# A change to a kernel

A Trainium2 kernel in raw Bass. Each change is traced through the code before it is run; then its result is given, and at the end why.

## The inputs

From the reference program:

~~~python
D_MODEL = 1024
BATCH = 1
SEQ = 128
DEPTH = 2
DEC_BATCH = 1
DEC_SEQ = 256
PAST_LEN = 128
GRID_W = 64
HA = 4
DHA = 64
A_W = HA * 2 * DHA
POOL_WINDOWS = (2, 4, 8, 16)
POOL_G = 4
POOL_GC = 128
POOL_W = POOL_G * POOL_GC
HC = 8
KVC = 2
REPC = HC // KVC
DHC = 64
WINDOW = 128
C_W = HC * DHC
N_BRANCH = 3
BRANCH_W = 512
QBLK = 128
SPLITS = (A_W, A_W, A_W, POOL_W, C_W, KVC * DHC, KVC * DHC)
IN_W = sum(SPLITS)
ROPE_BASE = 10000.0
ROT_HALF = 32
D_FF = 2816
N_EXP = 8
TOP_K = 2
D_FF_E = 1408
N_DENSE = (DEPTH + 1) // 2
N_MOE = DEPTH // 2
EPS = 1e-6
NEG_INF = -1e30
kernel_name = "hybrid_diffusion_prefix_step"
F32 = jnp.float32
_drawn_inputs = setup_inputs
def setup_inputs(seed: int = 0) -> dict:
    key = jax.random.key(seed)
    ks = iter(jax.random.split(key, 40))
    def nrm(shape, scale=1.0):
        return jax.random.normal(next(ks), shape, F32) * scale
    def gain(shape):
        return 1.0 + nrm(shape, 0.05)
    D = D_MODEL
    return {
        "x_prompt": nrm((BATCH, SEQ, D)),
        "x_sample": nrm((DEC_BATCH, DEC_SEQ, D)),
        "cache_diff_k": nrm((DEC_BATCH, DEPTH, PAST_LEN, HA, 2, DHA)),
        "cache_diff_v": nrm((DEC_BATCH, DEPTH, PAST_LEN, HA, 2 * DHA)),
        "cache_win_k": nrm((DEC_BATCH, DEPTH, PAST_LEN, KVC, DHC)),
        "cache_win_v": nrm((DEC_BATCH, DEPTH, PAST_LEN, KVC, DHC)),
        "c": nrm((DEC_BATCH, D)),
        "c_ctx": nrm((D,)),
        "w_ada": nrm((DEPTH, D, 6 * D), 0.5 * D ** -0.5),
        "b_ada": nrm((DEPTH, 6 * D), 0.01),
        "norm1_g": gain((DEPTH, D)),
        "norm2_g": gain((DEPTH, D)),
        "w_in": nrm((DEPTH, D, IN_W), D ** -0.5),
        "w_gate": nrm((DEPTH, D, N_BRANCH * D), D ** -0.5),
        "lam_p": nrm((DEPTH, 4, DHA), 0.1),
        "subln_g": gain((DEPTH, 2 * DHA)),
        "w_pool": nrm((DEPTH, POOL_G, POOL_GC, POOL_GC), POOL_GC ** -0.5),
        "pool_scale": gain((DEPTH, POOL_W)),
        "sink": nrm((DEPTH, HC), 0.5),
        "w_branch": nrm((DEPTH, N_BRANCH, BRANCH_W, D), BRANCH_W ** -0.5),
        "w_out": nrm((DEPTH, D, D), D ** -0.5),
        "w_ff_gate": nrm((N_DENSE, D, D_FF), D ** -0.5),
        "w_ff_up": nrm((N_DENSE, D, D_FF), D ** -0.5),
        "w_ff_down": nrm((N_DENSE, D_FF, D), D_FF ** -0.5),
        "w_router": nrm((N_MOE, D, N_EXP), D ** -0.5),
        "w_ex_gate": nrm((N_MOE, N_EXP, D, D_FF_E), D ** -0.5),
        "w_ex_up": nrm((N_MOE, N_EXP, D, D_FF_E), D ** -0.5),
        "w_ex_down": nrm((N_MOE, N_EXP, D_FF_E, D), D_FF_E ** -0.5),
        "final_g": gain((D,)),
    }
def setup_inputs(seed=0):
    import zlib
    import numpy as np
    out = dict(_drawn_inputs(seed))
    spreads = {}
    factors = {'cache_win_k': 3.122,
     'cache_win_v': 3.073,
     'b_ada': 2.898,
     'subln_g': 4.454,
     'pool_scale': 4.079,
     'sink': 22.681,
     'norm2_g': 2.674}
    for name, (base, spread) in spreads.items():
        noise = np.random.default_rng([zlib.crc32(name.encode()), seed]).standard_normal(out[name].shape)
        drawn = base * np.exp(spread * noise) if base else spread * noise
        out[name] = __import__('jax').numpy.asarray(drawn.astype(out[name].dtype))
    for name, factor in factors.items():
        out[name] = (out[name] * factor).astype(out[name].dtype)
    return out
~~~

## The kernel

This version passes the check below. Parts that the changes do not touch are left out, as marked.

~~~python
import math
from contextlib import ExitStack
import numpy as np
import concourse.bass as bass
from concourse import mybir
F32 = mybir.dt.float32
F32R = mybir.dt.float32r
ALU = mybir.AluOpType
ACT = mybir.ActivationFunctionType
X = mybir.AxisListType.X
P = 128
D = 1024
KD = D // P
DEPTH = 2
BLK = 3
# ... lines 16 to 29 left out
N_EXP = 8
# ... lines 31 to 103 left out
    before = (q[:, None] < q[None, :]).astype(np.float32)
# ... lines 105 to 111 left out
SLOT_COLS = 2 * P + BLK
def prefix_step_kernel(nc, a, outs, const):
    y_prompt, y_sample, new_dk, new_dv, new_wk, new_wv = outs
    ctx = ExitStack()
    with ctx:
# ... lines 117 to 169 left out
        posx = place("posx", [BLK, N_EXP])
# ... lines 171 to 176 left out
        fin = place("fin", [2, BLK])
# ... lines 178 to 226 left out
        gat = at("gat", T, oraw_at + 4096, shape=[BLK, P])
# ... lines 228 to 233 left out
        slotc = at("slotc", SLOT_COLS, slotc_at)
# ... lines 235 to 250 left out
        ps = ctx.enter_context(nc.psum_tensor("ps", [P, 8, 512], F32))
# ... lines 252 to 287 left out
        h2_tr, h2_ev, h2_out, slotc_in, pos_mm = sem("h2_tr"), sem("h2_ev"), sem("h2_out"), sem("slotc_in"), sem("pos_mm")
        x2_tr, x2_ev, g2_tr, g2_ready = sem("x2_tr"), sem("x2_ev"), sem("g2_tr"), sem("g2_ready")
        g2_out, rows_in, rt_rows, lrow_ready = sem("g2_out"), sem("rows_in"), sem("rt_rows"), sem("lrow_ready")
        pos_ready, gat_ready, idx_mm, idx_ready = sem("pos_ready"), sem("gat_ready"), sem("idx_mm"), sem("idx_ready")
# ... lines 292 to 294 left out
        esil_done, val_done, ht_done, ehh_done = sem("esil_done"), sem("val_done"), sem("ht_done"), sem("ehh_done")
        ehid_done, ya_ev, yv_ev, yd_out = sem("ehid_done"), sem("ya_ev"), sem("yv_ev"), sem("yd_out")
# ... lines 297 to 513 left out
        def _(pool):
# ... lines 515 to 544 left out
            pool.dma_start(slotc[:, :], const[:, C_SLOT:C_SLOT + SLOT_COLS]).then_inc(slotc_in, 16)
# ... lines 546 to 558 left out
            def store(q):
                pool.wait_ge(ya_ev, q + 2)
                pool.wait_ge(yv_ev, q + 2)
# ... lines 562 to 582 left out
        def _(pe):
# ... lines 584 to 909 left out
                        n = gate_slot(l, o, half, j)
                        if o == 0 or half or j:
                            pe.wait_ge(lo_done, split_count(n + 1))
                        if i and j == 0:
                            pe.wait_ge(gate_evac, 2 * i)
                        if o == half == 0:
                            pe.wait_ge(win_evac, evac_turn(l, V_A, 2) if j == 0 else evac_turn(l, U_B, 0))
                        if o and half == 0 and j == 0:
                            pe.wait_ge(e_done, 24 * l + 12 * o)
                        wide(l, n, slot(n, KD), (hhi, hlo))
                    n = branch_slot(l, o, half)
                    pe.wait_ge(lo_done, split_count(n + 1))
                    pe.wait_ge(o_ready, 3 * l + o + 1)
                    if o:
                        pe.wait_ge(ada_read, ada_turn(2 * l + o + 1))
                    if half:
                        pe.wait_ge(merge_done, i)
                    w = slot(n, 4)
                    for q in range(4):
                        if q == 2 and half and o < 2:
                            pe.wait_ge(gate_evac, 12 * l + 4 * (o + 1))
                            if o == 1:
                                pe.wait_ge(sinks_set, l + 1)
                            scores(l, o, 0)
                            scores(l, o, 1)
                        for k in range(4):
                            mm = mm3(ps[:, 4 + q, 0:T], [y[:, k, q * P:(q + 1) * P] for y in w],
                                     [y[:, k, :] for y in (ohi, olo)], k == 0, k == 3)
                    mm.then_inc(mm_done, 1)
            def out_projection(l):
                pe.wait_ge(merged_ready, 2 * l + 1)
                pe.wait_ge(gate_evac, 12 * (l + 1))
                first = [out_slot(l, j) for j in range(2)]
                for half in range(2):
                    pe.wait_ge(merged_ready, 2 * l + half + 1)
                    for n in first:
                        if half == 0:
                            pe.wait_ge(lo_done, split_count(n + 1))
                        w = slot(n, KD)
                        for j in range(2):
                            for k in range(4 * half, 4 * half + 4):
                                mm = mm3(ps[:, 2 * gate_pair(l, n) + j, 0:T], [y[:, k, j * P:(j + 1) * P] for y in w],
                                         [y[:, k, :] for y in (hhi, hlo)], k == 0, k == KD - 1)
                            if half:
                                mm.then_inc((half_done, mm_done)[j], 1)
                for j in range(2, 4):
                    n = out_slot(l, j)
                    if l == 1 and j == 2:
                        pe.wait_ge(merge_done, 6 * DEPTH)
                        for v in range(2):
                            mm = pe.transpose(ps[0:KD, 7, v * P:(v + 1) * P], mods[:, 1, G2:G2 + KD, v], ident)
                        mm.then_inc(g2_tr, 1)
                    pe.wait_ge(lo_done, split_count(n + 1))
                    pe.wait_ge(res_done, 8 * l + 2 * (j - 1))
                    wide(l, n, slot(n, KD), (hhi, hlo))
            def router():
                pe.wait_ge(wrout_in, 16)
                for k in range(KD):
                    if k % 2 == 0:
                        pe.wait_ge(chain_m, 8 * 3 + k + 2)
                        pe.wait_ge(mod_done, 4 * 3 + k // 2 + 1)
                    g = 32 * (k % 4)
                    mm = pe.matmul(ps[g:g + 32, 7, 0:T], wrout[:, k, :], macc[:, k, :], start=(k < 4), stop=(k >= 4),
                                   tile_position=(0, g))
                mm.then_inc(rt_rows, 1)
                pe.wait_ge(lrow_ready, 1)
                for b in range(BLK):
                    mm = pe.matmul(ps[:, 7, T + b * N_EXP:T + (b + 1) * N_EXP], lrow[:, b * P:(b + 1) * P], pick[:, 0:N_EXP],
                                   start=True, stop=True)
                mm.then_inc(rt_done, 1)
                for b in range(BLK):
                    pe.wait_ge(x2_ev, b + 1)
                    for k in range(KD):
                        mm = pe.transpose(ps[:, 2 * b + k // 4, (k % 4) * P:(k % 4 + 1) * P],
                                          macc[:, k, b * P:(b + 1) * P], ident)
                    mm.then_inc(h2_tr, 1)
                pe.wait_ge(sel_ready, 1)
                pe.wait_ge(slotc_in, 16)
                pe.matmul(ps[:, 6, 0:32], slotc[:, 0:P], selz[:, 24:56], start=True, stop=False)
                for c in range(1, 4):
# ... lines 990 to 1006 stand in the diff
                for k in range(KD):
                    mm = pe.transpose(ps[:, 2 + k // 4, (k % 4) * P:(k % 4 + 1) * P], xrow[:, k * P:(k + 1) * P], ident)
                mm.then_inc(xg_tr, 1)
            def hidden_turned(c, q):
                pe.wait_ge(val_done, q * 3 + (c + 4))
                pe.wait_ge(ehid_done, q * 3 + (c + 2))
                for i in range(CHUNKS[c] // P):
                    mm = pe.transpose(ps[:, 6 + c % 2, i * P:(i + 1) * P], evalu[:, i * P:(i + 1) * P], ident)
                mm.then_inc(ht_done, 1)
            def expert_task(q, more):
                n0 = UNITS_AT[1]
                for s in range(E_GU):
                    c, which, kh = s // 4, s % 4 // 2, s % 2
                    if s < 2:
                        pe.wait_ge(xg_ready, 2 * q + s + 1)
                    pe.wait_ge(lo_done, q * E_UNIT + split_count(n0 + s + 1))
                    if s % 4 == 0 and c != 1:
                        pe.wait_ge(val_done, q * 3 + (3 if c == 0 else 4))
                    w = [x[:, s % RING, 0:E_USED[s]].rearrange("p (k c) -> p k c", k=4) for x in (whi, wlo)]
                    for k in range(4):
                        kk = 4 * kh + k
                        mm = mm3(ps[:, 2 * (c % 2) + which, 0:CHUNKS[c]], [y[:, kk, :] for y in (xgh, xgl)],
                                 [y[:, k, :] for y in w], kk == 0, kk == KD - 1)
                    mm.then_inc(mm_done, 1)
                    if s in (5, 9):
                        hidden_turned(s // 4 - 1, q)
                    if s == 4 and more:
                        slots_of(q + 2)
                for i, f in enumerate(E_DOWN):
                    s = E_GU + i
                    pe.wait_ge(lo_done, q * E_UNIT + split_count(n0 + s + 1))
                    if i == 0:
                        pe.wait_ge(ya_ev, q + 1)
                        pe.wait_ge(yv_ev, q + 1)
                    if i in (0, 2, 4):
                        pe.wait_ge(ehid_done, q * 3 + (i // 2 + 4))
                    w = [x[:, s % RING, 0:E_USED[s]].rearrange("p (k c) -> p k c", c=D) for x in (whi, wlo)]
                    for c, kf in enumerate(f):
                        for m in range(2):
                            mm = mm3(ps[:, 4 + m, :], [y[:, kf, :] for y in (ehh, ehl)],
                                     [y[:, c, m * 512:(m + 1) * 512] for y in w], kf == 0, kf == KF - 1)
                    mm.then_inc(mm_done, 1)
                    if i == 0 and more:
                        rows_turned(q * 16 + 16)
                    if i == 1:
                        hidden_turned(2, q)
# ... lines 1053 to 1059 stand in the diff
            def last_rows(q):
                def others(b, bank):
                    for m in range(2):
                        pe.matmul(ps[:, bank + m, :], ident, ymax[:, b, 512 * m:512 * m + 512], start=True, stop=False)
                def chosen(b, bank, first):
                    for m in range(2):
                        mm = pe.matmul(ps[:, bank + m, :], gat[:, b, :], ysb[:, 512 * m:512 * m + 512], start=first, stop=True)
                    mm.then_inc(rows_mm, 1)
                pe.wait_ge(others_sum, 1)
                others(1, 2)
                pe.wait_ge(choice_ready, 1)
                pe.wait_ge(ya_ev, q + 2)
                pe.wait_ge(yv_ev, q + 2)
                chosen(0, 0, True)
                chosen(1, 2, False)
                pe.wait_ge(others_sum, 2)
                others(2, 6)
                chosen(2, 6, False)
            def experts():
                first_rows()
                for q in range(N_EXP - 2):
                    expert_task(q, True)
                pe.wait_ge(pos_ready, 1)
                last = pe.value_load(tasks[0:1, NQ:NQ + 1], min_val=N_EXP - 1, max_val=MAX_TASKS - 1)
                with pe.Fori(N_EXP - 2, last) as q:
                    expert_task(q, True)
                expert_task(last, False)
                last_rows(last)
            def units():
                n0 = UNITS_AT[0]
                pe.wait_ge(res_done, 8)
                for u in range(N_HALF):
                    def column(s, ks):
                        w = [x[:, s % RING, :].rearrange("p (w k c) -> p w k c", w=2, k=KD) for x in (whi, wlo)]
                        for j in range(2):
                            for k in ks:
                                mm = mm3(ps[:, 2 * (s % 2) + j, 0:T], [y[:, j, k, :] for y in w],
                                         [y[:, k, :] for y in (hhi, hlo)], k == 0, k == KD - 1)
                        if KD - 1 in ks:
                            mm.then_inc(mm_done, 1)
                    def first_column(s, highs):
                        w = [x[:, s % RING, :].rearrange("p (w k c) -> p w k c", w=2, k=KD) for x in (whi, wlo)]
                        for j in range(2):
                            out = ps[:, 2 * (s % 2) + j, 0:T]
                            if highs:
                                pe.matmul(out, w[0][:, j, 0, :], hhi[:, 0, :], start=True, stop=False)
                                pe.matmul(out, w[1][:, j, 0, :], hhi[:, 0, :], start=False, stop=False)
                            else:
                                pe.matmul(out, w[0][:, j, 0, :], hlo[:, 0, :], start=False, stop=False)
                    pe.wait_ge(first_high, 1)
                    for s in range(2):
                        pe.wait_ge(lo_done, u * UNIT + split_count(n0 + s + 1))
                        pe.wait_ge(unit_done, u * 8 + 2 * (s + 1))
                        first_column(s, True)
                    pe.wait_ge(first_ready, 1)
                    for s in range(2):
                        first_column(s, False)
                    for p in range(4):
                        pe.wait_ge(h_ready, 4 + p + 1)
                        for s in range(2):
                            column(s, (2 * p, 2 * p + 1) if p else (1,))
                        if u == 0 and p == 1:
                            ada_end(GAP1)
                    for s in range(2, GU):
                        pe.wait_ge(lo_done, u * UNIT + split_count(n0 + s + 1))
                        pe.wait_ge(hid_done, u * GU + (s - 1))
                        column(s, range(KD))
                    for i, f in enumerate(DOWN):
                        s = GU + i
                        pe.wait_ge(lo_done, u * UNIT + split_count(n0 + s + 1))
                        w = [x[:, s % RING, 0:len(f) * D].rearrange("p (k c) -> p k c", c=D) for x in (whi, wlo)]
                        if i == 0:
                            pe.wait_ge(unit_done, u * 8 + 8)
                            pe.wait_ge(ada_read, ada_turn(GAP1))
                        pe.wait_ge(hid_done, u * GU + (f[-1] + 1))
                        if f[-1] < KF - 1:
                            for c, kf in enumerate(f):
                                for m in (4, 5, 6, 7, 2, 3, 0, 1) if kf == 0 else range(KD):
                                    if kf == 0 and m in (2, 0):
                                        pe.wait_ge(hid_done, u * GU + (GU - m // 2))
# ... lines 1140 to 1186 left out
        def _(act):
            copy = ACT.Copy
            def table(f):
                act.activation(fin[:, 1, 1:2], epsc[:, :], f)
# ... lines 1191 to 1440 left out
            def expert_task(q, more):
                n0 = UNITS_AT[1]
                for s in range(E_UNIT):
                    if s and (more or s + 2 < E_UNIT):
                        expert_hi(s + 2, q)
                    if s in (2, 6, 10):
                        c = s // 4
                        act.wait_ge(mm_done, q * E_UNIT + (n0 + s))
                        act.wait_ge(val_done, q * 3 + (c + 3))
# ... lines 1450 to 1459 left out
                    if s == E_UNIT - 3 and not more:
                        act.wait_ge(choice_tr, 1)
                        act.activation(gat[:, :, :].rearrange("p b c -> p (b c)"), ps[:, 7, 0:T], copy).then_inc(choice_ready, 1)
# ... lines 1463 to 1472 left out
            def experts():
                act.activation(fin[:, 1, 0:1], epsc[:, :], copy).then_inc(ya_ev, 1)
# ... lines 1475 to 1486 left out
                act.activation(fin[:, 1, 0:1], epsc[:, :], ACT.Sqrt)
                for b in range(BLK):
                    act.wait_ge(fin_x, b + 1)
                    act.activation(ysq[:, :], xtok2[:, b, :], ACT.Square, accum_out=fin[:, 0, b:b + 1]).then_inc(fin_sq, 1)
                    act.wait_ge(fin_sq, b + 1)
                    act.activation(fin[:, 1, b:b + 1], fin[:, 0, b:b + 1], ACT.Sqrt, scale=1.0 / D, bias=epsc[:, 0:1]
# ... lines 1493 to 1528 left out
            for l in range(DEPTH):
# ... lines 1530 to 1589 left out
                else:
# ... lines 1591 to 1593 left out
                    for b in range(BLK):
                        act.wait_ge(h2_tr, b + 1)
                        act.activation(h2tok[:, b, :], ps[:, 2 * b:2 * b + 2, :].rearrange("p a c -> p (a c)"), copy
                                       ).then_inc(h2_ev, 1)
                    act.wait_ge(h2_ev, BLK)
# ... lines 1599 to 1602 left out
        def _(dve):
# ... lines 1604 to 1774 left out
                    if t == 2:
                        continue
                    normal(t - 1)
                    if kind == 0 and t in (5, 8, 11):
                        h = t // 3 - 1
                        dve.wait_ge(pv_done, st0 + 3 * (h + 1))
                        dve.tensor_copy(oraw[:, h, :], ps[:, 6, 0:T]).then_inc(o_evac, 1)
                    if t == 5 and kind:
                        merge_sum(l)
                normal(11)
                if kind == 0:
                    dve.wait_ge(e_done, 24 * l + 12)
                    dve.scalar_tensor_tensor(sums0[:, :], sums0[:, :], P * EPS, sums0[:, :], ALU.mult, ALU.mult).then_inc(sums_sq, 1)
                for j in range(2):
                    lo(gate_slot(l, kind + 1, 0, j))
                if kind == 0:
                    dve.wait_ge(orms_done, l + 1)
                    dve.reciprocal(osq[:, 3, :], osq[:, 3, :]).then_inc(orec_done, 1)
            def heads_scaled(l):
                dve.wait_ge(ospread_done, l + 1)
                dve.scalar_tensor_tensor(oraw[:, :, :], oraw[:, :, :], subg[:, l:l + 1], ps[:, 4:8, 0:T], ALU.mult, ALU.mult
                                         ).then_inc(on_done, 1)
            def o_low(l, o):
                dve.wait_ge(oh_done, 3 * l + o + 1)
                dve.tensor_tensor(olo[:, :, :], oraw[:, :, :], ohi[:, :, :].bitcast(F32), ALU.subtract).then_inc(o_ready, 1)
            def merge_sum(l):
                dve.wait_ge(merge_top, 2 * l + 2)
                dve.wait_ge(merge_read, 4 * l + 2)
                dve.tensor_tensor(macc[:, 4:KD, :], macc[:, 4:KD, :], gbuf[:, :, :], ALU.add).then_inc(merge_done, 1)
            def merge(l, o, half):
                dve.wait_ge(mm_done, branch_slot(l, o, half) + 1)
                dve.wait_ge(gate_evac, 12 * l + 4 * o + 2 * half + 2)
                dst = macc[:, 4 * half:4 * half + 4, :]
                if half and o < 2:
                    for q in (2, 0):
                        x = dve.scalar_tensor_tensor((dst if o == 0 else gbuf)[:, q:q + 2, :], gbuf[:, q:q + 2, :], 1.0,
                                                     ps[:, 4 + q:6 + q, 0:T], ALU.add, ALU.mult)
                        x.then_inc(merge_top if q else merge_read if o else merge_done, 1)
                elif o == 0:
                    dve.scalar_tensor_tensor(dst, gbuf[:, :, :], 1.0, ps[:, 4:8, 0:T], ALU.add, ALU.mult).then_inc(merge_done, 1)
                else:
                    dve.scalar_tensor_tensor(gbuf[:, :, :], gbuf[:, :, :], 1.0, ps[:, 4:8, 0:T], ALU.add, ALU.mult
                                             ).then_inc(merge_read, 1)
                    dve.wait_ge(merge_read, 4 * l + 2 * (o - 1) + half + 1)
                    dve.tensor_tensor(dst, dst, gbuf[:, :, :], ALU.add).then_inc(merge_done, 1)
            def merged_low(l, half):
                k = slice(4 * half, 4 * half + 4)
                dve.wait_ge(mh_done, 2 * l + half + 1)
                dve.scalar_tensor_tensor(hlo[:, k, :], macc[:, k, :], 0.5, hhi[:, k, :].bitcast(F32), ALU.mult, ALU.subtract
                                         ).then_inc(merged_ready, 1)
            def residual(l, n, j):
                for c in range(2):
                    m = 2 * j + c
                    if c:
                        dve.wait_ge(mm_done, n + 1)
                    else:
                        dve.wait_ge(half_done, 4 * l + j + 1)
                    for v, t in ((0, slice(P, T)), (1, slice(0, P))):
                        x = dve.scalar_tensor_tensor(xT[:, m, t], ps[:, 2 * gate_pair(l, n) + c, t], mods[:, l, G1 + m, v:v + 1],
                                                     xT[:, m, t], ALU.mult, ALU.add)
                    x.then_inc(res_done, 1)
            def router():
                dve.wait_ge(rt_done, 1)
                lg, ex = rsm[:, :, 8:16], rsm[:, :, 8:16]
                sel = selz[:, 24:48].rearrange("p (b e) -> p b e", b=BLK)
                link(dve.tensor_copy(lg, ps[:, 7, T:T + BLK * 8].rearrange("p (b e) -> p b e", b=BLK)))
                mx = small[:, 0, 0:BLK]
                pairs = [P, BLK, 8, 8]
                mine, other = lg.unsqueeze(3).to_broadcast(pairs), lg.unsqueeze(2).to_broadcast(pairs)
                gt, eq = (rcmp[:, i].rearrange("p b (e j) -> p b e j", e=8) for i in range(2))
                first_wins = tri.rearrange("p (e j) -> p e j", e=8).unsqueeze(1).to_broadcast(pairs)
                dve.tensor_tensor(gt, other, mine, ALU.is_gt)
                link(dve.tensor_tensor(eq, other, mine, ALU.is_equal))
                link(dve.tensor_tensor(eq, eq, first_wins, ALU.mult))
                link(dve.tensor_tensor(gt, gt, eq, ALU.add))
                link(dve.tensor_reduce(sel, gt, X, ALU.add))
                dve.tensor_scalar(sel, sel, 1.5, None, ALU.is_lt).then_inc(sel_ready, 1)
                link(dve.tensor_reduce(mx, lg, X, ALU.max))
                dve.tensor_tensor(lg, lg, mx.unsqueeze(2).to_broadcast([P, BLK, 8]), ALU.subtract).then_inc(rt_sub, 1)
                dve.wait_ge(pos_mm, 1)
# ... lines 1855 to 1862 stand in the diff
                link(dve.scalar_tensor_tensor(count, tk[:, 3, 0:8], 1.0, count, ALU.add, ALU.add))
                square8 = by_task[:, 0, 0:8, :]
                link(dve.tensor_tensor(square8, tri.rearrange("p (e j) -> p e j", e=8),
                                       count.unsqueeze(1).to_broadcast([P, 8, 8]), ALU.mult))
                link(dve.tensor_reduce(first, square8, X, ALU.add))
                link(dve.tensor_tensor(behind, first, count, ALU.add))
                index = slotc[:, P:P + NQ].unsqueeze(2).to_broadcast([P, NQ, 8])
                begun = by_task[:, 0]
                dve.tensor_tensor(begun, first.unsqueeze(1).to_broadcast([P, NQ, 8]), index, ALU.is_gt)
                link(dve.tensor_tensor(owner[:, :, :], behind.unsqueeze(1).to_broadcast([P, NQ, 8]), index, ALU.is_gt))
                link(dve.tensor_tensor(owner[:, :, :], owner[:, :, :], begun, ALU.subtract))
                base = tk[:, 4, :]
                dve.tensor_tensor(by_task[:, 0], owner[:, :, :], slotc[:, P:P + 8].unsqueeze(1).to_broadcast([P, NQ, 8]), ALU.mult)
                link(dve.tensor_tensor(by_task[:, 1], owner[:, :, :], first.unsqueeze(1).to_broadcast([P, NQ, 8]), ALU.mult))
                dve.tensor_reduce(tk[:, 5, :], by_task[:, 0], X, ALU.add)
                link(dve.tensor_reduce(base, by_task[:, 1], X, ALU.add))
                link(dve.tensor_tensor(base, slotc[:, P:P + NQ], base, ALU.subtract))
                link(dve.tensor_scalar(base, base, float(P), 1.0, ALU.mult, ALU.add))
# ... lines 1881 to 1886 stand in the diff
                link(x)
# ... lines 1888 to 1898 stand in the diff
                dve.wait_ge(rt_exp, 1)
                g8 = gwe[:, :, :]
                link(dve.tensor_tensor(g8, ex, sel, ALU.mult))
                link(dve.tensor_reduce(mx, g8, X, ALU.add))
                link(dve.reciprocal(mx, mx))
                link(dve.tensor_tensor(g8, g8, mx.unsqueeze(2).to_broadcast([P, BLK, 8]), ALU.mult))
            def row_numbers():
                g8, first, row, other = gwe[:, :, :], tk[:, 1, 0:8], rowx[:, 0], rowx[:, 1]
                sel = selz[:, 24:48].rearrange("p (b e) -> p b e", b=BLK)
                link(dve.tensor_scalar(tk[:, 4, 0:8], first, float(P), None, ALU.mult))
                link(dve.tensor_tensor(row, sel, tk[:, 4, 0:8].unsqueeze(1).to_broadcast([P, BLK, 8]), ALU.mult))
                link(dve.tensor_tensor(row, row, posx[:, :, :], ALU.add))
                link(dve.tensor_reduce(rowf[:, 1, :], row, X, ALU.max))
                link(dve.tensor_reduce(rowf[:, 2, :], row, X, ALU.add))
                link(dve.scalar_tensor_tensor(rowf[:, 0, :], rowf[:, 2, :], -1.0, rowf[:, 1, :], ALU.add, ALU.subtract))
            def row_shares():
                g8, row, other = gwe[:, :, :], rowx[:, 0], rowx[:, 1]
                link(dve.tensor_tensor(other, row, rowf[:, 1, :].unsqueeze(2).to_broadcast([P, BLK, 8]), ALU.is_equal))
                link(dve.tensor_tensor(other, other, g8, ALU.mult))
                link(dve.tensor_reduce(wrow[:, 1, :], other, X, ALU.add))
                link(dve.tensor_tensor(other, g8, other, ALU.subtract))
                link(dve.tensor_reduce(wrow[:, 0, :], other, X, ALU.add))
                link(dve.tensor_scalar(rowf[:, 1, :], rowf[:, 1, :], -1.0, None, ALU.add))
                dve.tensor_copy(rowi[:, :, :], rowf[:, 0:2, :]).then_inc(row_ready, 1)
                link(dve.tensor_scalar(tk[:, 4, 0:1], tk[:, 3, 0:1], float(P), None, ALU.mult))
                link(dve.tensor_tensor(rowf[:, 2, :], tk[:, 4, 0:1].to_broadcast([P, BLK]), rowf[:, 1, :], ALU.is_gt))
                link(dve.tensor_tensor(wrow[:, 2, :], rowf[:, 2, :], wrow[:, 1, :], ALU.mult))
            def choice(q):
                for b in range(BLK):
                    x = dve.tensor_scalar(gat[:, b, :], slotc[:, P:2 * P], posq[:, b, bass.ds(q, 1)], wrow[:, 1, b:b + 1],
                                          ALU.is_equal, ALU.mult)
                x.then_inc(gat_ready, 1)
            def token_matrix(pos, q):
                for b in range(BLK):
                    x = dve.tensor_scalar(gat[:, b, :], slotc[:, P:2 * P], pos(b), slotc[:, 2 * P + b:2 * P + b + 1],
                                          ALU.is_equal, ALU.mult)
                x.then_inc(token_part, 1)
                dve.wait_ge(token_part, 2 * q + 1)
                dve.tensor_tensor(gat[:, 0, :], gat[:, 0, :], gat[:, 1, :], ALU.add).then_inc(token_part, 1)
                dve.wait_ge(token_part, 2 * q + 2)
                dve.tensor_tensor(gat[:, 0, :], gat[:, 0, :], gat[:, 2, :], ALU.add).then_inc(gat_ready, 1)
            def token_of(n, col):
                dve.wait_ge(idx_mm, n - 1)
                dve.tensor_copy(idxi[:, col:col + 1], ps[:, 7, 0:1]).then_inc(idx_ready, 1)
            def gathered_low(n):
                dve.wait_ge(xgh_done, n - 1)
                dve.tensor_tensor(xgl[:, :, :].rearrange("p k c -> p (k c)"), ps[:, 2:4, :].rearrange("p a c -> p (a c)"),
                                  xgh[:, :, :].rearrange("p k c -> p (k c)").bitcast(F32), ALU.subtract).then_inc(xg_ready, 2)
            def first_low(h):
                dve.wait_ge(half_high, h + 1)
                k = slice(4 * h, 4 * h + 4)
                dve.tensor_tensor(xgl[:, k, :].rearrange("p k c -> p (k c)"), ps[:, 2 + h, :],
                                  xgh[:, k, :].rearrange("p k c -> p (k c)").bitcast(F32), ALU.subtract).then_inc(xg_ready, 1)
            def expert_lo(s, q):
                m = s % E_UNIT
                dve.wait_ge(hi_done, q * E_UNIT + split_count(UNITS_AT[1] + s + 1))
                dve.tensor_tensor(wlo[:, m % RING, 0:E_USED[m]], mraw[m % MRAW][:, 0:E_USED[m]],
                                  whi[:, m % RING, 0:E_USED[m]].bitcast(F32), ALU.subtract).then_inc(lo_done, 1)
            def expert_task(q, more):
                n0 = UNITS_AT[1]
                for s in range(E_UNIT):
                    if s in (4, 8, 12):
                        c = s // 4 - 1
                        dve.wait_ge(mm_done, q * E_UNIT + (n0 + s))
                        dve.wait_ge(esil_done, q * 3 + (c + 1))
                        dve.tensor_tensor(evalu[:, 0:CHUNKS[c]], esil[:, 0:CHUNKS[c]], ps[:, 2 * (c % 2) + 1, 0:CHUNKS[c]],
                                          ALU.mult).then_inc(val_done, 1)
                    if more or s + 2 < E_UNIT:
                        expert_lo(s + 2, q)
                    if s in (6, 10, 14):
                        c = (s - 6) // 4
                        dve.wait_ge(ehh_done, q * 3 + (c + 1))
                        k = slice(4 * c, 4 * c + CHUNKS[c] // P)
                        dve.tensor_tensor(ehl[:, k, :].rearrange("p k c -> p (k c)"), ps[:, 6 + c % 2, 0:CHUNKS[c]],
                                          ehh[:, k, :].rearrange("p k c -> p (k c)").bitcast(F32), ALU.subtract
                                          ).then_inc(ehid_done, 1)
                    if s == 2 and more:
                        dve.wait_ge(xg_tr, q + 1)
                        token_matrix(lambda b: posq[:, b, bass.ds(q + 1, 1)], q)
                    if s == 6 and more:
# ... lines 1979 to 1997 left out
                dve.tensor_copy(ysb[:, 512:D], ps[:, 5, :]).then_inc(yv_ev, 1)
            def experts():
# ... lines 2000 to 2011 left out
                def scaled(b):
                    dve.wait_ge(fin_std, b + 1)
                    link(dve.reciprocal(fin[:, 1, b:b + 1], fin[:, 1, b:b + 1]))
                    dve.scalar_tensor_tensor(xtok2[:, b, :], xtok2[:, b, :], fin[:, 1, b:b + 1], rows[:, 2, :],
# ... lines 2016 to 2149 left out
~~~

## The check

Each version is built for the chip and then run in the instruction-level simulator with its race detector on. The run must end, and the outputs must be finite and agree with the reference within bounds. A version can fail by a data race, a semaphore race, a deadlock, NaN or inf, wrong values, a read of memory that it has not written, or a refusal by the build. The simulator fills memory that was never written with NaN and refuses most reads of bytes that still belong to an earlier tile.

## Change 1, to the kernel above

~~~diff
--- before.py
+++ after.py
@@ -990,17 +990,18 @@
                     mm = pe.matmul(ps[:, 6, 0:32], ones[:, :], selz[:, 24 - 8 * c:56 - 8 * c], start=False, stop=(c == 3))
                 mm.then_inc(pos_mm, 1)
             def first_rows():
-                pe.wait_ge(gat_ready, 1)
-                pe.wait_ge(h2_ev, BLK)
                 for k in range(KD):
                     for b in range(BLK):
+                        if k == 0:
+                            pe.wait_ge(gat_ready, b + 1)
+                            pe.wait_ge(h2_ev, max(b + 1, 2))
                         mm = pe.matmul(ps[:, 2 + k // 4, (k % 4) * P:(k % 4 + 1) * P], h2tok[:, b, k * P:(k + 1) * P],
                                        gat[:, b, :], start=(b == 0), stop=(b == BLK - 1))
                     if k == 3:
                         mm.then_inc(half_rows, 1)
                 mm.then_inc(xg_tr, 1)
             def slots_of(n):
-                pe.wait_ge(gat_ready, n)
+                pe.wait_ge(gat_ready, n + 2)
                 pe.matmul(ps[:, 7, 0:1], gat[:, 0, :], ones[:, 0:1], start=True, stop=True).then_inc(idx_mm, 1)
             def rows_turned(arrived):
                 pe.wait_ge(xr_in, arrived)
@@ -1053,7 +1054,7 @@
                     if i == 2 and not more:
                         choice_turned(q)
             def choice_turned(q):
-                pe.wait_ge(gat_ready, q + 2)
+                pe.wait_ge(gat_ready, q + 4)
                 for b in range(BLK):
                     mm = pe.transpose(ps[:, 7, b * P:(b + 1) * P], gat[:, b, :], ident)
                 mm.then_inc(choice_tr, 1)
@@ -1855,8 +1856,8 @@
                 pos = ps[:, 6, 0:BLK * 8].rearrange("p (b e) -> p b e", b=BLK)
                 link(dve.scalar_tensor_tensor(posx[:, :, :], pos, 1.0, sel, ALU.add, ALU.mult))
                 for b in range(BLK):
-                    x = dve.tensor_scalar(gat[:, b, :], slotc[:, P:2 * P], 1.0, posx[:, b, 0:1], ALU.add, ALU.is_equal)
-                x.then_inc(gat_ready, 1)
+                    dve.tensor_scalar(gat[:, b, :], slotc[:, P:2 * P], 1.0, posx[:, b, 0:1], ALU.add, ALU.is_equal
+                                      ).then_inc(gat_ready, 1)
                 count, first, behind = tk[:, 0, 0:8], tk[:, 1, 0:8], tk[:, 2, 0:8]
                 link(dve.tensor_scalar(tk[:, 3, 0:8], ps[:, 6, 24:32], P + 0.5, None, ALU.is_gt))
                 link(dve.tensor_scalar(count, ps[:, 6, 24:32], 2 * P + 0.5, None, ALU.is_gt))
@@ -1881,6 +1882,10 @@
                 link(dve.tensor_scalar(tk[:, 3, 0:1], tk[:, 2, 7:8], -1.0, None, ALU.add))
                 dve.tensor_copy(tasks[:, 0:NQ], tk[:, 5, :])
                 dve.tensor_copy(tasks[:, NQ:NQ + 1], tk[:, 3, 0:1]).then_inc(pos_ready, 1)
+                dve.memset(fin[:, 0, 0:1], 0.0).then_inc(val_done, 3)
+                dve.memset(fin[:, 0, 1:2], 0.0).then_inc(ehid_done, 3)
+                dve.memset(fin[:, 0, 2:3], 0.0).then_inc(yv_ev, 1)
+                first_low(0)
                 for b in range(BLK):
                     x = dve.tensor_tensor(by_task[:, b], owner[:, :, :], posx[:, b, :].unsqueeze(1).to_broadcast([P, NQ, 8]),
                                           ALU.mult)
@@ -1888,11 +1893,7 @@
                 link(dve.tensor_reduce(posq[:, :, :], by_task[:, :, :, :], X, ALU.add))
                 link(dve.tensor_tensor(posq[:, :, :], posq[:, :, :], base.unsqueeze(1).to_broadcast([P, BLK, NQ]),
                                        ALU.subtract))
-                dve.memset(fin[:, 0, 0:1], 0.0).then_inc(val_done, 3)
-                dve.memset(fin[:, 0, 1:2], 0.0).then_inc(ehid_done, 3)
-                dve.memset(fin[:, 0, 2:3], 0.0).then_inc(yv_ev, 1)
-                for h in range(2):
-                    first_low(h)
+                first_low(1)
             def shares():
                 ex, mx = rsm[:, :, 8:16], small[:, 0, 0:BLK]
                 sel = selz[:, 24:48].rearrange("p (b e) -> p b e", b=BLK)
~~~

### Trace

1. The hunks, in order.
- PE `first_rows`: the two waits `gat_ready >= 1` and `h2_ev >= BLK` become, inside `k == 0`, `gat_ready >= b + 1` and `h2_ev >= max(b + 1, 2)`. Touches banks 2 and 3, `h2tok`, `gat`.
- PE `slots_of`: the `gat_ready` target moves from n to n + 2.
- PE `choice_turned`: the target moves from q + 2 to q + 4.
- DVE router: each of the three `gat[:, b, :]` writes now increments `gat_ready`.
- DVE router: three `fin` memsets (`val_done` +3, `ehid_done` +3, `yv_ev` +1) and `first_low(0)` move ahead of the `by_task`/`posq` block.
- DVE router: only `first_low(1)` remains after that block.

2. Do the `gat_ready` numbers agree? The router leaves it at 3. `token_matrix(..., q)` adds one per call, at its last add, so after call q it is 4 + q. `slots_of(q + 2)` waits for q + 4. For q = 0 that is 4, the first token matrix; for q = 5 it is 9, the sixth. In the `Fori` body the same expression holds with a register. With `last` the final task, calls 0 to last − 1 leave 3 + last, `choice(last)` makes last + 4, and `choice_turned(last)` waits for last + 4. All printed targets match. Any `gat_ready` wait in left-out lines cannot be checked here.

3. Can `gat_ready >= 1` be met by another write? All printed increments come from DVE, whose queue the Trainium skill's PSUM page calls strict FIFO, and each rides on its own producer. Value 1 is `gat[:, 0, :]`, 2 is `gat[:, 1, :]`, 3 is `gat[:, 2, :]`. The matmul with b reads only `gat[:, b, :]` after `gat_ready >= b + 1`. At k = 1 to 7 there is no wait, but k = 0, b = 2 has already seen 3. The order is sound.

4. Are banks 2 and 3 free when PE starts? The h2 transposes of block b went to banks 2b and 2b + 1: b = 0 to 0 and 1, b = 1 to 2 and 3, b = 2 to 4 and 5. ACT evacuates with `ps[:, 2 * b:2 * b + 2, :]` and one `h2_ev` each. The first matmul of `first_rows`, k = 0, b = 0, writes bank 2. A wait of only 1 would allow ACT to be still reading bank 2; `max(b + 1, 2)` requires 2, so banks 2 and 3 have been read. For b = 1 the value is 2, with `h2tok[:, 1]` written; for b = 2 it is 3. Meanwhile ACT may read banks 4 and 5, which differ from bank 2. That placement of the constant 2 closes both the collision and the overwrite.

5. Does pausing inside k = 0 spoil accumulation? The k = 0 group opens with `start=(b == 0)`, then b = 1, 2 add, then k = 1 opens in other columns. PE issues nothing else to bank 2 in between, so no second clear hits an open group. At k = 3 `half_rows` goes up after bank 2 is complete, as PE matmuls complete in order.

6. Does the earlier `first_low(0)` deadlock? It waits `half_high >= 1`, which ACT's half high supplies after `half_rows`. That needs `gat_ready` 3 and `h2_ev` 3. DVE has raised `gat_ready` to 3 already, and `h2_ev` needs only transposes and ACT copies. The ACT lines between `h2_ev` and `half_high` are left out. Still, between the new and old place of `first_low(0)` DVE issues only `link`ed arithmetic; the signals `pos_ready`, `val_done`, `ehid_done`, `yv_ev` all precede it in both versions. Nothing named for another engine has been pushed behind the wait. No cycle appears.

7. Bank use by `first_low(0)`: DVE reads `ps[:, 2, :]` after the half high signal, while PE may write bank 3 (k = 4 to 7) and ACT may read bank 3. These are different banks. The next PE writer of bank 2 is expert s = 4 (c = 1), which comes after s = 1 waited `xg_ready >= 2`, that is `first_low(1)`. Bank 2 is free by then.

8. Does raising `val_done` to 3 early release someone onto buffers DVE still uses? PE's s = 0 waits `val_done >= 3` and `xg_ready >= 1`; it may now run during the `by_task` block. It writes bank 0 and reads `xgh`/`xgl` k = 0 to 3, which half 0 has filled. Bank 0 was evacuated before PE passed `h2_ev`. The DVE block uses `by_task`, `owner`, `posx`, `base` and `posq`, no PSUM.

9. ACT's first `esil` step, s = 2, waits `val_done >= 3` and also `mm_done >= n0 + 2`. That needs expert s = 1 on PE, which waits `xg_ready >= 2`. That increment sits on `first_low(1)`, issued after `link` of `posq`. So even if `esil` shared bytes with `by_task`, this chain would order it.

10. `ehid_done` early: `hidden_turned(0, 0)` waits for `ehid_done >= 2` and `val_done >= 4`; the fourth `val_done` is the first `evalu` product, later on DVE. The printed `yv_ev` readers want q + 1 in the down phase or q + 2 in `store`; the down phase also follows many `mm_done` steps. No printed reader gets an unsafe release.

11. The `fin` memsets: row 0 columns 0 to 2 are written by DVE; ACT's early dummy write is `fin[:, 1, 0:1]`, other bytes. The later accumulators into row 0 follow `fin_x`. Shape `[2, BLK]` has column 2, so the access is in bounds.

12. Does `first_low(0)` overwrite input of the block now behind it? It writes `xgl[:, 0:4, :]`; the block reads `owner`, `posx`, `base`. `posx` is its own `place`, and `row_numbers` still reads `posx` and `tk`, and `row_shares` still reads `tk`. The places of `xgl`, `owner` and `by_task` are left out, so an overlay of the last two cannot be excluded from the printed lines; none is shown either. The other order holds: `base` was `link`ed before, and the earlier `by_task` reductions were followed by `link`s.

13. Reuse of `gat`: `token_matrix` at q = 0 waits `xg_tr >= 1`, raised by the last `first_rows` matmul, so no read of the three blocks is outstanding.

14. Weighing: counters, banks and releases all close on printed lines. The riskiest new access is PE's first write to bank 2 before all h2 copies are done, closed by `pe.wait_ge(h2_ev, max(b + 1, 2))`. The residue is the unseen placement of `xgl` against `owner` and `by_task`, and unseen `gat_ready` waits. The forecast is a pass.

Verdict before the run: it passes the check (chance of passing: 84 in 100).

### Result

The version passed the check. It also gave the right result on a Trainium2 chip.

## Why change 1 passed

A near version failed with a data race:

~~~text
PsumBankConflict: PSUM bank conflict (core 0): PE WRITE(ps) and the earlier Activation READ(ps) both use PSUM bank 2, partitions 0-31, and nothing orders them: the earlier instruction is Activation instruction #525 and engine PE is only synchronized with Activation instructions through #524.
Prior Instruction I-10959 : ACT Activation wait:S[h2_tr]>=2 out=[dt.float32@h2tok_131_set+1024:[[3072, 128], [1, 1024]]] in=[dt.float32@ps_set+1024:[[4096, 128], [1, 1024]], 0, 1, 0] func=ActivationFunctionType.Copy  update:S[h2_ev]++1
[cut]
~~~

From that version to this one:

~~~diff
--- before.py
+++ after.py
@@ -995,5 +995,5 @@
                         if k == 0:
                             pe.wait_ge(gat_ready, b + 1)
-                            pe.wait_ge(h2_ev, b + 1)
+                            pe.wait_ge(h2_ev, max(b + 1, 2))
                         mm = pe.matmul(ps[:, 2 + k // 4, (k % 4) * P:(k % 4 + 1) * P], h2tok[:, b, k * P:(k + 1) * P],
                                        gat[:, b, :], start=(b == 0), stop=(b == BLK - 1))
~~~

The tightest place is the first matmul of `first_rows`, which writes PSUM bank 2 with k = 0, b = 0. The old `h2_ev >= BLK` meant that all three ACT copies were done. The new waits let PE start after fewer. ACT copies block b from `ps[:, 2 * b:2 * b + 2, :]`, so banks 2 and 3 are read by block 1's copy, the second `h2_ev` increment. `pe.wait_ge(h2_ev, max(b + 1, 2))` therefore asks for 2 before the first write; block 2's copy reads banks 4 and 5, which that matmul does not touch.

The near version had `pe.wait_ge(h2_ev, b + 1)`, which at b = 0 asks only for 1. Its message names a PE write and the earlier Activation read on bank 2, PE being synchronized only through #524. The read, #525, waits `h2_tr` >= 2 and starts at ps offset 1024, which at 512 columns a bank is bank 2: the block 1 copy. The rule comes from the message and from the PSUM page: two engines on one bank and quadrant must be ordered.

The `gat_ready` counts also agree: 3 from the router, then one per token matrix and one from `choice`, against `n + 2` and `q + 4`.

The trace in hindsight. The forecast was right. Step 4 decided it: it named a wait of 1 as leaving ACT on bank 2, and the near version's message shows exactly that. Recounted, step 2 holds: `token_matrix` at q = 0 gives 4, and at q = 5 gives 9, matching `slots_of(q + 2)`. Step 13's "raised by the last `first_rows` matmul" matches the final `xg_tr` increment. Step 10 leaves out one printed `yv_ev` reader: `last_rows` also waits for `q + 2`, which is no unsafe release either. Step 6 rested on left-out ACT lines before the half high signal, and step 12 on unseen places of `xgl`, `owner` and `by_task`; step 2 left unseen `gat_ready` waits open. The simulator pass settles these for that run; the chip run gave a right result, but does not show ordering on every schedule.

To carry over. When one wait for all evacuations is split into per-block waits, check which PSUM banks the first write reuses and which evacuation frees them, as well as which block the matmul reads.
